# Final RMS norm: the last multiply by the root shared between VectorE and GpSimd

A Trainium2 kernel in raw Bass, reviewed for correctness before it was run.

## The reference

~~~python
import math, functools
import jax, jax.numpy as jnp
from jax import lax
import numpy as np
D_MODEL = 2048
BATCH = 1
SEQ = 256
DEPTH = 1
DEC_BATCH = 8
DEC_SEQ = 1
PAST_LEN = 2048
PAGE_SIZE = 128
CONV_WIDTH = D_MODEL // 2
RET_WIDTH = D_MODEL - CONV_WIDTH
RET_HEADS = 8
RET_HEAD_DIM = RET_WIDTH // RET_HEADS
CONV_K = 3
RET_CHUNK = 128
ROPE_BASE = 10000.0
IN_WIDTH = 3 * CONV_WIDTH + 4 * RET_WIDTH
PEER_HEADS = 8
PEER_NKEYS = 128
PEER_N = PEER_NKEYS * PEER_NKEYS
PEER_QDIM = 256
PEER_HALF = PEER_QDIM // 2
PEER_TOPK = 16
PEER_TOKEN_BLOCK = 128
EPS = 1e-6
GN_EPS = 1e-5
kernel_name = "hymba_conv_retention_peer_step"
def rmsnorm(x, g):
    xf = x.astype(jnp.float32)
    y = xf * lax.rsqrt(jnp.mean(xf * xf, axis=-1, keepdims=True) + EPS) * g.astype(jnp.float32)
    return y.astype(x.dtype)
def rotary(x, pos):
    half = x.shape[-1] // 2
    inv = ROPE_BASE ** (-jnp.arange(half, dtype=jnp.float32) / half)
    ang = pos.astype(jnp.float32)[:, None] * inv[None, :]
    cos = jnp.cos(ang)[None, :, None, :]
    sin = jnp.sin(ang)[None, :, None, :]
    x1, x2 = x[..., :half], x[..., half:]
    return jnp.concatenate([x1 * cos - x2 * sin, x1 * sin + x2 * cos], axis=-1)
def retention(q, k, v, s0):
    b, t, nh, d = q.shape
    c = math.gcd(t, RET_CHUNK)
    n = t // c
    log_g = jnp.log(1.0 - 2.0 ** (-5.0 - jnp.arange(nh, dtype=jnp.float32)))
    i = jnp.arange(c, dtype=jnp.float32)
    diff = i[:, None] - i[None, :]
    decay = jnp.where(diff[None] >= 0, jnp.exp(jnp.maximum(diff, 0.0)[None] * log_g[:, None, None]), 0.0)
    xi = jnp.exp((i[:, None] + 1.0) * log_g[None, :])
    zeta = jnp.exp((c - 1.0 - i[:, None]) * log_g[None, :])
    g_c = jnp.exp(c * log_g)
    def to_chunks(a):
        return a.reshape(b, n, c, nh, d).transpose(1, 0, 2, 3, 4)
    def step(s, blk):
        qc, kc, vc = blk
        sc = jnp.einsum('bnhd,bmhd->bhnm', qc, kc) * decay[None]
        o_in = jnp.einsum('bhnm,bmhe->bnhe', sc, vc)
        o_cross = jnp.einsum('bnhd,bhde->bnhe', qc, s) * xi[None, :, :, None]
        s_new = g_c[None, :, None, None] * s + jnp.einsum('bmhd,bmhe->bhde', kc * zeta[None, :, :, None], vc)
        return s_new, o_in + o_cross
    s_fin, out = lax.scan(step, s0, (to_chunks(q), to_chunks(k), to_chunks(v)))
    out = out.transpose(1, 0, 2, 3, 4).reshape(b, t, nh, d)
    return out, s_fin
def mixer(h, conv_buf, ret_state, pos, w_in, conv_w, ret_gn_g, ret_gn_b, w_out):
    b, t, _ = h.shape
    proj = jnp.einsum('btd,de->bte', h, w_in)
    cuts = [CONV_WIDTH, 2 * CONV_WIDTH, 3 * CONV_WIDTH,
            3 * CONV_WIDTH + RET_WIDTH, 3 * CONV_WIDTH + 2 * RET_WIDTH, 3 * CONV_WIDTH + 3 * RET_WIDTH]
    bg, cg, hc, q, k, v, g = jnp.split(proj, cuts, axis=-1)
    u = cg * hc
    full = jnp.concatenate([conv_buf.astype(u.dtype), u], axis=1)
    conv_out = sum([full[:, j:j + t] * conv_w[j] for j in range(CONV_K)])
    y_conv = bg * conv_out
    new_buf = full[:, t:]
    qh = rotary(q.reshape(b, t, RET_HEADS, RET_HEAD_DIM).astype(jnp.float32), pos)
    kh = rotary(k.reshape(b, t, RET_HEADS, RET_HEAD_DIM).astype(jnp.float32), pos) * (RET_HEAD_DIM ** -0.5)
    vh = v.reshape(b, t, RET_HEADS, RET_HEAD_DIM).astype(jnp.float32)
    o, s_new = retention(qh, kh, vh, ret_state.astype(jnp.float32))
    mu = jnp.mean(o, axis=-1, keepdims=True)
    var = jnp.mean(jnp.square(o - mu), axis=-1, keepdims=True)
    o = ((o - mu) * lax.rsqrt(var + GN_EPS)).reshape(b, t, RET_WIDTH)
    o = o * ret_gn_g.astype(jnp.float32) + ret_gn_b.astype(jnp.float32)
    y_ret = (jax.nn.silu(g.astype(jnp.float32)) * o).astype(h.dtype)
    y = jnp.concatenate([y_conv, y_ret], axis=-1)
    out = jnp.einsum('bte,ed->btd', y, w_out)
    return out, new_buf.astype(conv_buf.dtype), s_new.astype(ret_state.dtype)
def peer(h, w_q, sub_keys, u_tab, v_tab):
    b, t, d = h.shape
    nt = b * t
    blk = math.gcd(nt, PEER_TOKEN_BLOCK)
    xb_all = h.reshape(nt // blk, blk, d)
    def block(xb):
        q = jnp.einsum('td,de->te', xb, w_q).reshape(blk, PEER_HEADS, 2, PEER_HALF).astype(jnp.float32)
        sc = jnp.einsum('thcd,hckd->thck', q, sub_keys.astype(jnp.float32))
        v1, i1 = lax.top_k(sc[:, :, 0], PEER_TOPK)
        v2, i2 = lax.top_k(sc[:, :, 1], PEER_TOPK)
        cand = (v1[..., :, None] + v2[..., None, :]).reshape(blk, PEER_HEADS, PEER_TOPK * PEER_TOPK)
        cidx = (i1[..., :, None] * PEER_NKEYS + i2[..., None, :]).reshape(blk, PEER_HEADS, PEER_TOPK * PEER_TOPK)
        best, pos = lax.top_k(cand, PEER_TOPK)
        idx = jnp.take_along_axis(cidx, pos, axis=-1)
        gate = jax.nn.softmax(best, axis=-1)
        u = u_tab[idx]
        act = jax.nn.gelu(jnp.einsum('td,thkd->thk', xb, u).astype(jnp.float32), approximate=False)
        w = (gate * act).astype(xb.dtype)
        return jnp.einsum('thk,thkd->td', w, v_tab[idx])
    return lax.map(block, xb_all).reshape(b, t, d)
def trunk(x, conv_bufs, ret_states, pos, norm_mix_g, w_in, conv_w, ret_gn_g, ret_gn_b, w_out,
          norm_ffn_g, peer_w_q, peer_sub_keys, peer_u, peer_v, norm_final_g):
    new_conv, new_ret = [], []
    for l in range(DEPTH):
        mix, cb, rs = mixer(rmsnorm(x, norm_mix_g[l]), conv_bufs[l], ret_states[l], pos,
                            w_in[l], conv_w[l], ret_gn_g[l], ret_gn_b[l], w_out[l])
        x = x + mix
        x = x + peer(rmsnorm(x, norm_ffn_g[l]), peer_w_q[l], peer_sub_keys[l], peer_u[l], peer_v[l])
        new_conv.append(cb)
        new_ret.append(rs)
    return rmsnorm(x, norm_final_g), jnp.stack(new_conv), jnp.stack(new_ret)
def setup_inputs(seed: int = 0) -> dict:
    key = jax.random.key(seed)
    ks = jax.random.split(key, 16)
    f32 = jnp.float32
    nrm = lambda k, s, sc: jax.random.normal(k, s, f32) * sc
    return {
        'x_prompt': nrm(ks[0], (BATCH, SEQ, D_MODEL), 1.0),
        'x_sample': nrm(ks[1], (DEC_BATCH, DEC_SEQ, D_MODEL), 1.0),
        'state_conv': nrm(ks[2], (DEPTH, DEC_BATCH, CONV_K - 1, CONV_WIDTH), 1.0),
        'state_ret': nrm(ks[3], (DEPTH, DEC_BATCH, RET_HEADS, RET_HEAD_DIM, RET_HEAD_DIM), 1.0),
        'norm_mix_g': 1.0 + nrm(ks[4], (DEPTH, D_MODEL), 0.02),
        'w_in': nrm(ks[5], (DEPTH, D_MODEL, IN_WIDTH), D_MODEL ** -0.5),
        'conv_w': nrm(ks[6], (DEPTH, CONV_K, CONV_WIDTH), CONV_K ** -0.5),
        'ret_gn_g': 1.0 + nrm(ks[7], (DEPTH, RET_WIDTH), 0.02),
        'ret_gn_b': nrm(ks[8], (DEPTH, RET_WIDTH), 0.02),
        'w_out': nrm(ks[9], (DEPTH, D_MODEL, D_MODEL), D_MODEL ** -0.5),
        'norm_ffn_g': 1.0 + nrm(ks[10], (DEPTH, D_MODEL), 0.02),
        'peer_w_q': nrm(ks[11], (DEPTH, D_MODEL, PEER_HEADS * PEER_QDIM), D_MODEL ** -0.5),
        'peer_sub_keys': nrm(ks[12], (DEPTH, PEER_HEADS, 2, PEER_NKEYS, PEER_HALF), PEER_HALF ** -0.5),
        'peer_u': nrm(ks[13], (DEPTH, PEER_N, D_MODEL), D_MODEL ** -0.5),
        'peer_v': nrm(ks[14], (DEPTH, PEER_N, D_MODEL), PEER_HEADS ** -0.5),
        'norm_final_g': 1.0 + nrm(ks[15], (D_MODEL,), 0.02),
    }
def reference(x_prompt, x_sample, state_conv, state_ret, norm_mix_g, w_in, conv_w, ret_gn_g, ret_gn_b,
              w_out, norm_ffn_g, peer_w_q, peer_sub_keys, peer_u, peer_v, norm_final_g):
    weights = (norm_mix_g, w_in, conv_w, ret_gn_g, ret_gn_b, w_out, norm_ffn_g,
               peer_w_q, peer_sub_keys, peer_u, peer_v, norm_final_g)
    p_conv0 = jnp.zeros((DEPTH, BATCH, CONV_K - 1, CONV_WIDTH), state_conv.dtype)
    p_ret0 = jnp.zeros((DEPTH, BATCH, RET_HEADS, RET_HEAD_DIM, RET_HEAD_DIM), state_ret.dtype)
    pos_p = jnp.arange(SEQ, dtype=jnp.int32)
    y_prompt, prompt_state_conv, prompt_state_ret = trunk(x_prompt, p_conv0, p_ret0, pos_p, *weights)
    pos_s = PAST_LEN + jnp.arange(DEC_SEQ, dtype=jnp.int32)
    y_sample, sample_state_conv, sample_state_ret = trunk(x_sample, state_conv, state_ret, pos_s, *weights)
    return (y_prompt, y_sample, prompt_state_conv, prompt_state_ret, sample_state_conv, sample_state_ret)
_drawn_inputs = setup_inputs
def setup_inputs(seed=0):
    import zlib
    import numpy as np
    out = dict(_drawn_inputs(seed))
    spreads = {}
    factors = {'ret_gn_g': 11.877, 'ret_gn_b': 12.096, 'norm_final_g': 20.664, 'norm_ffn_g': 12.939}
    for name, (base, spread) in spreads.items():
        noise = np.random.default_rng([zlib.crc32(name.encode()), seed]).standard_normal(out[name].shape)
        drawn = base * np.exp(spread * noise) if base else spread * noise
        out[name] = __import__('jax').numpy.asarray(drawn.astype(out[name].dtype))
    for name, factor in factors.items():
        out[name] = (out[name] * factor).astype(out[name].dtype)
    return out
~~~

## The kernel before

This version passed the check below.

Parts that the change does not touch are left out, as marked.

~~~python
from contextlib import ExitStack, contextmanager
import numpy as np
import concourse.bass as bass
from concourse import mybir
F32 = mybir.dt.float32
F32R = mybir.dt.float32r
U32 = mybir.dt.uint32
BF16 = mybir.dt.bfloat16
ALU = mybir.AluOpType
ACT = mybir.ActivationFunctionType
AX = mybir.AxisListType
P = 128
D = 2048
NPROMPT, NSAMPLE = 256, 8
T = NPROMPT + NSAMPLE
CH = D // P
HEADS = 8
HD = 128
PAST = 2048
NK, TOPK = 128, 16
SETS = 2 * HEADS
PICKS = HEADS * TOPK
EPS, GN_EPS = 1e-6, 1e-5
HALF = 8
HCOLS = HALF * P
RING = 4
BANKS = 4
PITCH = P + T % P
SQ_RING = 4
FINAL = ((0, 4), (4, 4), (8, 4), (12, 2), (14, 1), (15, 1))
GROUP = 8
GROUPS = NK // GROUP
SPAN = 64
GB = 8
BATCHES = T // GB
STAGED = 3
BLOCKS = BATCHES // STAGED
QUAD = 4
QUADS = SPAN // QUAD
PARTS = 3
LEAD = 7
MIXED = GROUPS - LEAD
assert GROUPS * GROUP == 2 * SPAN and BATCHES * GB == T and BLOCKS * STAGED == BATCHES and GROUP == 2 * QUAD
T_HEADS, T_CONV, T_OUT, T_Q = 4 * HEADS, 3 * HEADS, CH, SETS
W_CONV = T_HEADS
W_OUT = W_CONV + T_CONV
W_Q = W_OUT + T_OUT
W_U0 = W_Q + T_Q
W_MAIN = W_U0 + GROUP
TILES_ROUND = 2 * GROUP
TILES = W_MAIN + (GROUPS - 1) * TILES_ROUND + GROUP
OUTS_ROUND = GROUP + CH
C_LEAD = W_U0
C_MAIN = C_LEAD + LEAD * GROUP
C_TAIL = C_MAIN + MIXED * TILES_ROUND
# ... lines 56 to 58 left out
FREED_MAIN = FREED_U0 + LEAD * GROUP // BANKS
FREED_TAIL = FREED_MAIN + MIXED * OUTS_ROUND // BANKS
CONST_LOADS = 7
LEAD_TILES = LEAD * GROUP
ROUTE_AT = 32
ROUTE = ((LEAD + 1) * GROUP - ROUTE_AT) * T
LISTS = 8320
BATCH_AT = 31
LEAD_BATCHES, ROUND_BATCHES = {}, {}
# ... lines 68 to 81 left out
EXP_AT = 15
TURN_AT = 27
RECTS = ((0, 1, 16), (1, 3, 8), (4, 4, 3), (8, 8, 1))
NCAND = sum(na * nb for _, na, nb in RECTS)
ROW_LENGTHS = [nb for _, na, nb in RECTS for _ in range(na)]
ROW_STARTS = [sum(ROW_LENGTHS[:a]) for a in range(TOPK)]
TOK = ((0, 128), (128, 128), (256, 8))
ROWS = ((P, slice(0, 2)), (NSAMPLE, slice(2, 3)))
CHUNK_ORDER = [HEADS * part + h for h in range(HEADS) for part in (5, 4, 3, 6)] + \
              [HEADS * part + j for j in range(HEADS) for part in (2, 1, 0)]
CONSTS = {}
# ... lines 93 to 100 left out
NCONST = layout_consts()
KEEP = CONSTS["cosq"][0]
# ... lines 103 to 148 left out
def build(nc, halves, xT, conv_state, ret_state, norm_mix, conv_w, gn_g, gn_b, norm_ffn, keysT, norm_fin,
          consts, out_yT, out_conv, out_pret, out_sret):
    with ExitStack() as ctx:
        def sb(name, shape, dt=F32, scope=ctx):
            return scope.enter_context(nc.sbuf_tensor(name, shape, dt))
        def sem(name):
            return ctx.enter_context(nc.semaphore(name))
# ... lines 156 to 227 left out
        values = nc.dram_tensor("values", (P, NSAMPLE), F32).ap()
        gates = nc.dram_tensor("gates", (2 * QUADS, P, BLOCKS, QUAD, STAGED * GB), F32).ap()
# ... lines 230 to 286 left out
        bank = [ctx.enter_context(nc.psum_tensor(f"bank{b}", [P, 512], F32)) for b in range(8)]
# ... lines 288 to 312 left out
        ms_ready = sem("ms_ready")
        root_ready = sem("root_ready")
        norm_ready = sem("norm_ready")
        swap_ready = sem("swap_ready")
# ... lines 317 to 346 left out
        sc_done = sem("sc_done")
        sc_ready = sem("sc_ready")
        top_done = sem("top_done")
        packed_in = sem("packed_in")
        packed_done = sem("packed_done")
        unpacked_in = sem("unpacked_in")
        gate_shift = sem("gate_shift")
        gate_exp = sem("gate_exp")
        picks_ready = sem("picks_ready")
        picks_turned = sem("picks_turned")
        gb_ready = sem("gb_ready")
        gb_used = sem("gb_used")
        gb_out = sem("gb_out")
        gates_stored = [sem(f"gates_stored{i}") for i in range(2)]
        first_gates = [sem(f"first_gates{i}") for i in range(2)]
        gates_in = [sem(f"gates_in{i}") for i in range(2)]
        gt_ready = sem("gt_ready")
        wh_ready = sem("wh_ready")
        w_ready = sem("w_ready")
        y_scaled = sem("y_scaled")
        y_out = sem("y_out")
        stored = sem("stored")
        conv_stored = sem("conv_stored")
        dve_step = sem("dve_step")
        block = ctx.enter_context(nc.Block())
        def steps_of(h):
            if not isinstance(h, int):
                return True, True, True
            return h < HEADS, 1 <= h <= HEADS, h >= 2
        def y_turn(c):
            return {HEADS - 1: HEADS, HEADS: HEADS - 1}.get(c, c)
        def loads_tiles(h):
            return not isinstance(h, int) or h <= HEADS
        def of_head(name, p, n=1):
            return table(name)[:, bass.ds(p * n, n)]
        def tokens_of(b):
            return bass.ds(b * GB, GB)
        def slot_of(g, k):
            return bass.ds((g % LEAD) * GROUP + k, 1)
        def stage_of(b):
            return b % 2 if b < BLOCKS else 0
        def stored_of(b, i):
            return sum(stage_of(n) == i for n in range(b))
# ... lines 390 to 392 left out
        def expanded(buf):
            if buf is None:
                return wexp_hi, wexp_lo
            return xhi[:, buf * GROUP:(buf + 1) * GROUP], xlo[:, buf * GROUP:(buf + 1) * GROUP]
        def u_tile(g):
            return W_U0 if isinstance(g, int) and g == 0 else W_MAIN + (g - 1) * TILES_ROUND
        def v_tile(g):
            last = isinstance(g, int) and g == GROUPS - 1
            return W_MAIN + g * TILES_ROUND + (0 if last else GROUP)
        @block.sync
        def _(sp):
            def x_block(c):
                sp.dma_start(acc[:, 4 * c:4 * c + 4, :], xT[:, 4 * c:4 * c + 4, :]).then_inc(x_in[c], 16)
            def first_half(s):
                sp.dma_start(raw[:, s], halves[s]).then_inc(raw_full[s], 16)
            sp.dma_start(gains[:, 0, :], norm_mix).then_inc(gain_in, 16)
            x_block(0)
            first_half(0)
# ... lines 411 to 414 left out
            first_half(2)
            sp.dma_start(keep[:], consts[:, 0:KEEP]).then_inc(keep_in, 16)
            first_half(3)
            def fetch(n, at):
                for s in range(RING):
                    sp.wait_ge(lo_done, n + s - (RING - 1))
                    sp.dma_start(raw[:, s], halves[at + s]).then_inc(raw_full[s], 16)
            turns = 2 * GROUP // RING
            with sp.Fori(1, 2 * (C_LEAD + GROUP) // RING) as r:
                fetch(r * RING, r * RING)
            with sp.Fori(1, LEAD) as g:
                for i in range(turns):
                    fetch(2 * (C_LEAD + g * GROUP) + i * RING, 2 * u_tile(g) + i * RING)
            with sp.Fori(0, MIXED) as g:
                n = 2 * (C_MAIN + g * TILES_ROUND)
                for i in range(turns):
                    fetch(n + i * RING, 2 * u_tile(g + LEAD) + i * RING)
                for i in range(turns):
                    fetch(n + 2 * GROUP + i * RING, 2 * v_tile(g) + i * RING)
            with sp.Fori(MIXED, GROUPS - 1) as g:
                for i in range(turns):
                    fetch(2 * (C_TAIL + (g - MIXED) * GROUP) + i * RING, 2 * v_tile(g) + i * RING)
            g = GROUPS - 1
            for i in range(turns):
                fetch(2 * (C_TAIL + (g - MIXED) * GROUP) + i * RING, 2 * v_tile(g) + i * RING)
            for b, (c, n) in enumerate(FINAL):
                sp.wait_ge(y_out, b + 1)
                sp.dma_start(out_yT[:, c:c + n, :], acc[:, c:c + n, :]).then_inc(stored, 16)
            sp.wait_ge(stored, len(FINAL) * 16)
            sp.wait_ge(conv_stored, 16)
            sp.wait_ge(st_stored, 32 * HEADS)
        @block.gpsimd
        def _(pool):
            pool.wait_ge(x_in[3], 16)
            pool.dma_start(tables[:], consts[:, KEEP:NCONST]).then_inc(consts_in, 16)
            for i, g in ((1, norm_ffn), (2, norm_fin)):
                pool.dma_start(gains[:, i, :], g).then_inc(consts_in, 16)
            pool.dma_start(gn[:, 0, :], gn_g).then_inc(consts_in, 16)
            pool.dma_start(gn[:, 1, :], gn_b).then_inc(consts_in, 16)
            pool.dma_start(cw[:], conv_w).then_inc(consts_in, 16)
            pool.dma_start(sconv[:], conv_state).then_inc(consts_in, 16)
            sret = ret_state.rearrange("b h d e -> h d b e")
            sret_out = out_sret.rearrange("b h d e -> h d b e")
            pool.dma_start(s_old[:], sret[0]).then_inc(s_in, 16)
            def head(h, last):
                pool.wait_ge(bank_free[0], h + 1)
                pool.dma_start(values, vT[:, NPROMPT:T]).then_inc(values_saved, 16)
                pool.wait_ge(values_saved, 16 * h + 16)
                if h:
                    pool.wait_ge(outer_ready, h)
                pool.dma_start(vs_all[:].rearrange("p e b -> p (e b)"),
                               values.rearrange("e b -> (e b)").unsqueeze(0).to_broadcast([P, P * NSAMPLE]))\
                    .then_inc(values_in, 16)
                pool.wait_ge(snew_ready, 2 * h + 2)
                pool.dma_start(sret_out[h], s_new[:]).then_inc(st_stored, 16)
                if not last:
                    pool.dma_start(s_old[:], sret[h + 1]).then_inc(s_in, 16)
                pool.wait_ge(state2_ready, h + 1)
# ... lines 473 to 481 left out
            pool.dma_start(rows_sb.rearrange("p n a -> p (n a)"), consts[:, at:at + n]).then_inc(keys_in, 16)
            pool.wait_ge(sc_ready, SETS)
            for h in range(HEADS):
                pool.dma_start(packed[h * NSAMPLE:(h + 1) * NSAMPLE], samp[0:NSAMPLE, h]).then_inc(packed_in, 16)
            pool.wait_ge(packed_done, 1)
            for h in range(HEADS):
                rows = slice(h * NSAMPLE, (h + 1) * NSAMPLE)
                pool.dma_start(picks[0:NSAMPLE, :, 2, h], pkpicks[rows]).then_inc(unpacked_in, 16)
            def store_gates(b):
                half, i = b // BLOCKS, stage_of(b)
                pool.wait_ge(gb_out, (b + 1) * STAGED)
                pool.dma_start(gates[half * QUADS:(half + 1) * QUADS, :, b % BLOCKS].rearrange("q p k t -> p q (k t)"),
                               stages[i].rearrange("p (q k) t -> p q (k t)", k=QUAD)).then_inc(gates_stored[i], 16)
            for b in range(BLOCKS):
                store_gates(b)
            wait_gates(pool, 0)
            for i in range(2):
                pool.dma_start(here[:, i], gates[i]).then_inc(first_gates[i], 16)
            for b in range(BLOCKS, 2 * BLOCKS):
                store_gates(b)
            wait_gates(pool, 1)
        @block.scalar
        def _(act):
            def hi_half(r, off):
                s = off % RING
                act.wait_ge(raw_full[s], 16 * (r + off // RING + 1))
                if not (isinstance(r, int) and RING * r + off < RING):
                    act.wait_ge(half_used, RING * r + off - (RING - 1))
                nc.scalar.copy(whi[:, s], raw[:, s]).then_inc(hi_done, 1)
            def ahead(r, k):
                hi_half(r, 2 * k + 2)
                hi_half(r, 2 * k + 3)
            def tile_done(r, k):
                act.wait_ge(half_used, RING * r + 2 * k + 2)
            def squares_of(c, n, src):
                if not (isinstance(n, int) and n < CH + 2):
                    act.wait_ge(sq_used, n - 1)
                nc.scalar.activation(pair[:, c % 2], src, ACT.Square).then_inc(sq_ready, 1)
            def root(n):
                act.wait_ge(ms_ready, n - 1)
                nc.scalar.activation(rstd, meansq, ACT.Abs_reciprocal_sqrt).then_inc(root_ready, 1)
            def root_of_sum(n):
                act.wait_ge(sum_done, n)
                nc.scalar.activation(rstd, bank[7][:, 0:T], ACT.Abs_reciprocal_sqrt, scale=1.0 / D)\
                    .then_inc(root_ready, 1)
            def load_root(n):
                nc.scalar.activation(warm[:, n + 1:n + 2], warm[:, 0:1], ACT.Abs_reciprocal_sqrt)
            def state_part(p, n):
                sem_, of, done = ((snew_ready, s_new, s_part1), (s_rest1, s_rest, s_part2))[n]
                for t in range(2):
                    act.wait_ge(sem_, 2 * p + t + 1)
                    some = slice(4 * t, 4 * t + 4)
                    nc.scalar.copy(s_parts[:, n, some], of[:, some]).then_inc(done, 1)
            def high_y(p):
                act.wait_ge(y_made, p + 1)
                nc.scalar.copy(xhi[:, bass.ds(p, 1), :], yv[:].unsqueeze(1)).then_inc(y_high, 1)
            def swap(k):
                nc.scalar.copy(swapped[0:64, k - 1], bank[k][64:128, 0:T])
                nc.scalar.copy(swapped[64:128, k - 1], bank[k][0:64, 0:T]).then_inc(swap_ready, 1)
            def times_gains(i, c):
                nc.scalar.activation(xghi[:, c, :], acc[:, c, :], ACT.Identity, scale=gains[:, i, c:c + 1])\
                    .then_inc(xh_ready, 1)
            act.wait_ge(warm_set, 1)
# ... lines 545 to 554 left out
            def first_squares():
                hi_half(0, 2)
                hi_half(0, 3)
                for c in range(CH):
                    if c >= SQ_RING + 2:
                        act.wait_ge(sq_used, c - SQ_RING + 1)
                    place = squares[:, c % SQ_RING] if c > 1 else pair[:, c]
                    nc.scalar.activation(place, acc[:, c, :], ACT.Square).then_inc(sq_ready, 1)
                    if c == HALF - 1:
                        hi_half(0, 4)
# ... lines 565 to 569 left out
            def head(h):
# ... lines 571 to 576 left out
                if att:
                    act.wait_ge(turned, h)
                    nc.scalar.copy(v_tok[:], bank[4][:, 0:2 * P].rearrange("p (c e) -> p c e", c=2))
                    nc.scalar.activation(k_tok[:], bank[5][:, 0:2 * P].rearrange("p (c e) -> p c e", c=2),
                                         ACT.Identity, scale=of_head("zeta", h - 1)).then_inc(tok_ready, 1)
                if norm:
                    root(h)
# ... lines 584 to 589 left out
                if att:
                    act.wait_ge(st_done, h)
                    nc.scalar.copy(state1[:], bank[7][:, 0:P]).then_inc(s1_ready, 1)
                    state_part(h - 1, 1)
                if tiles:
# ... lines 595 to 600 left out
                if att:
                    act.wait_ge(o_done, h)
                    nc.scalar.copy(oT[:, 0:NPROMPT], bank[6][:, 0:NPROMPT]).then_inc(o_ready, 1)
                if tiles:
                    tile_done(r, 2)
# ... lines 606 to 637 left out
            def scores_out(j, b):
# ... lines 639 to 646 left out
                nc.scalar.activation(samp_sets[0:NSAMPLE, bass.ds(j, 1)],
                                     bank[4 + b][0:NSAMPLE, 2 * NK:3 * NK].unsqueeze(1), ACT.Identity,
                                     scale=r_tok[0:NSAMPLE, 2:3]).then_inc(sc_ready, 1)
            r0 = W_Q // 2
            act.wait_ge(keys_in, 32)
            def query_tiles(i):
                for k in range(4):
# ... lines 654 to 658 left out
                    if not (first and k < 2):
                        act.wait_ge(sc_done, i * 4 + k - 1)
                    nc.scalar.copy(qs[k % 2][:, 0:T], bank[k][:, 0:T]).then_inc(q_ready, 1)
                    if not (first and k == 0):
                        scores_out(i * 4 + k - 1, (k - 1) % 2)
                    act.wait_ge(x2_ready, i * 4 + k + 1)
                    nc.scalar.copy(xhi[:, bass.ds(i * 4 + k, 1), :], pair[:, k % 2].unsqueeze(1)).then_inc(x2h_ready, 1)
            query_tiles(0)
            with act.Fori(1, SETS // 4) as i:
# ... lines 668 to 699 left out
            def weigh_hi(g, j, freed, buf):
                for k in (2 * j, 2 * j + 1):
                    if k == 0:
                        act.wait_ge(half_used, freed)
                    act.wait_ge(gt_ready, g * GROUP + k + 1)
                    nc.scalar.copy(expanded(buf)[0][:, k:k + 1], hid[:, slot_of(g, k)]).then_inc(wh_ready, 1)
                if j % 2 and g + 1 < GROUPS:
                    fetch_gates(g + 1, j // 2)
            def rounds(g):
                r = C_MAIN // 2 + g * (TILES_ROUND // 2)
                for k in range(TILES_ROUND):
# ... lines 711 to 713 left out
                    if k < QUAD:
                        weigh_hi(g, k, RING * r, None)
                    elif g == MIXED - 1 and GROUP <= k < GROUP + QUAD:
                        weigh_hi(g + 1, k - GROUP, RING * r + 2 * GROUP, 0)
# ... lines 718 to 720 left out
            def v_round(g, buf):
                r = C_TAIL // 2 + (g - MIXED) * (GROUP // 2)
                for k in range(GROUP):
                    ahead(r, k)
                    if k < QUAD:
                        weigh_hi(g + 1, k, RING * r, 1 - buf)
            for g in range(MIXED):
                rounds(g)
            for g in range(MIXED, GROUPS - 1):
                v_round(g, (g - MIXED) % 2)
            load_root(2)
            r = C_TAIL // 2 + (GROUPS - 1 - MIXED) * (GROUP // 2)
            for c in range(CH):
                if c % 2 == 0 and c // 2 < GROUP - 1:
                    ahead(r, c // 2)
                act.wait_ge(bank_free[c % BANKS],
                            FREED_TAIL + (GROUPS - 1 - MIXED) * (CH // BANKS) + c // BANKS + 1)
                squares_of(c, 2 * CH + c, acc[:, c, :])
                nc.scalar.activation(acc[:, c, :], acc[:, c, :], ACT.Identity, scale=gains[:, 2, c:c + 1])\
                    .then_inc(y_scaled, 1)
            root_of_sum(3)
        @block.tensor
        def _(pe):
            def from_last(x):
                return x[..., ::-1] if len(x.shape) == 2 else x.rearrange("p a t -> p (a t)")[:, ::-1]
            def half(r, off, out, mh, ml, start, stop, waits=()):
                s = off % RING
                pe.wait_ge(lo_done, RING * r + off + 1)
                back = out[:, ::-1]
                for c in range(HALF):
                    for sem_, need in (waits[c] if c in waits else ()):
                        pe.wait_ge(sem_, need)
                    high, low = from_last(mh[c]), from_last(ml[c])
                    nc.tensor.matmul(back, whi[:, s, c], high, start=start and c == 0, stop=False)
                    nc.tensor.matmul(back, wlo[:, s, c], high, start=False, stop=False)
                    mm = nc.tensor.matmul(back, whi[:, s, c], low, start=False, stop=stop and c == HALF - 1)
                mm.then_inc(half_used, 1)
            def out_free(o4, off):
                if o4 is None or isinstance(o4, int) and BANKS * o4 + off < BANKS:
                    return
                pe.wait_ge(bank_free[off % BANKS], o4 + off // BANKS)
            def tile(r, k, o4, off, hi_, lo_, waits=({}, {}), between=None):
                out_free(o4, off)
                b = bank[off % BANKS][:, 0:T]
# ... lines 765 to 770 left out
            def sum_over_partitions(n):
# ... lines 772 to 774 left out
                parts = {1: (pair[:, 0], pair[:, 1]), 2: (total,), 3: (total, pair[:, 1])}[n]
                for i, part in enumerate(parts):
                    if n == 3 and i:
                        pe.wait_ge(sq_ready, 3 * CH)
                    mm = nc.tensor.matmul(bank[7][:, 0:T], ones, part, start=i == 0, stop=i == len(parts) - 1)
                mm.then_inc(sum_done, 1)
            def norm_waits(base):
# ... lines 782 to 803 left out
            def outputs(p):
# ... lines 805 to 815 left out
                mm.then_inc(o_done, 1)
            def mean(p):
                pe.wait_ge(o_ready, p + 1)
                pe.wait_ge(os_ready, p + 1)
# ... lines 820 to 823 left out
            def head(h):
                r, first = h * 2, isinstance(h, int) and h == 0
                tiles, att, _ = steps_of(h)
                for k, part in enumerate((turn, states, outputs, mean)):
                    if att:
                        part(h - 1)
                    if tiles:
                        tile(r, k, h, k, xghi, xglo, norm_waits(0) if first and k == 0 else ({}, {}),
                             (lambda: sum_over_partitions(1)) if first and k == 2 else None)
                    elif loads_tiles(h):
# ... lines 834 to 863 left out
            def query_tiles(i):
                first = isinstance(i, int) and i == 0
                for k in range(4):
                    w = norm_waits(CH // 2) if first and k == 0 else ({}, {})
                    if first:
                        pe.wait_ge(x1_ready, CH - BANKS + k + 1)
# ... lines 870 to 920 left out
            for b, src in ((4, pick1), (5, pick2), (6, pgate)):
                for t, (t0, n) in enumerate(TOK):
                    flat = src[:, t].rearrange("p h k -> p (h k)")
                    mm = nc.tensor.transpose(bank[b][:, t0:t0 + n], flat[0:n], ident[0:n, 0:n])
# ... lines 925 to 929 left out
            def v_tiles(r, k0, o4, off0, g, buf, hook):
                w_hi, w_lo = expanded(buf)
                for k in range(GROUP):
                    for s in range(2):
                        off = off0 + 2 * k + s
                        out_free(o4, off)
                        w = {0: [(w_ready, (g + 1) * GROUP)]} if k == 0 and s == 0 else {}
                        half(r, 2 * (k0 + k) + s, bank[off % BANKS][:, 0:T], [w_hi[:, c] for c in range(GROUP)],
                             [w_lo[:, c] for c in range(GROUP)], True, True, w)
                    hook(k0 + k)
            def rounds(g):
# ... lines 941 to 945 left out
                for k in range(GROUP):
                    tile(r, k, o4, k, xhi, xlo)
                    hook(k)
                v_tiles(r, GROUP, o4, GROUP, g, None, hook)
            def v_round(g, buf):
                v_tiles(C_TAIL // 2 + (g - MIXED) * (GROUP // 2), 0, FREED_TAIL + (g - MIXED) * (CH // BANKS), 0, g, buf,
                        lambda k: None)
            for g in range(MIXED):
                rounds(g)
            for g in range(MIXED, GROUPS):
                v_round(g, (g - MIXED) % 2)
            sum_over_partitions(3)
        @block.vector
        def _(dve):
            v = nc.vector
            ch = Chain(dve, dve_step)
            v.memset(warm[:, 0:1], 1.0).then_inc(warm_set, 1)
            def lo_half(r, off):
                s = off % RING
                dve.wait_ge(hi_done, RING * r + off + 1)
                v.tensor_tensor(wlo[:, s], raw[:, s], whi[:, s].bitcast(F32), ALU.subtract).then_inc(lo_done, 1)
            def ahead(r, k):
                lo_half(r, 2 * k + 2)
                lo_half(r, 2 * k + 3)
            def tile_done(r, k):
                dve.wait_ge(half_used, RING * r + 2 * k + 2)
            def mean_square(scale, eps, src, need):
                for s_, n_ in need:
                    dve.wait_ge(s_, n_)
                v.tensor_scalar(meansq, src, scale, eps, ALU.mult, ALU.add).then_inc(ms_ready, 1)
            def reciprocal_root(n, out=rstd, mean=meansq, scale=1.0):
                dve.wait_ge(root_ready, n)
                ch.did(v.scalar_tensor_tensor(out=newton, in0=rstd, scalar=-0.5 * scale, in1=mean, op0=ALU.mult, op1=ALU.mult))
                ch.wait()
                ch.did(v.tensor_tensor(newton, newton, rstd, ALU.mult))
                ch.wait()
                ch.did(v.scalar_tensor_tensor(out=out, in0=newton, scalar=1.5, in1=rstd, op0=ALU.add, op1=ALU.mult))
                ch.wait()
            def times_gains_low(i, c):
                dve.wait_ge(xh_ready, i * CH + c + 1)
                ins = v.scalar_tensor_tensor(out=xglo[:, c, :], in0=acc[:, c, :], scalar=gains[:, i, c:c + 1],
                                             in1=xghi[:, c, :].bitcast(F32), op0=ALU.mult, op1=ALU.subtract)
                if c % 2:
                    ins.then_inc(norm_ready, 1)
            for c in range(CH):
                times_gains_low(0, c)
                if c == 3:
                    lo_half(0, 0)
                if c == 11:
                    lo_half(0, 1)
            def add_square(c, n, of):
                dve.wait_ge(sq_ready, n + 1)
                if c == 0:
                    v.tensor_scalar(total, of, EPS * D / P, None, ALU.add).then_inc(sq_used, 1)
                else:
                    dve.wait_ge(sq_used, n)
                    v.tensor_tensor(total, total, of, ALU.add).then_inc(sq_used, 1)
            def first_norm():
                for c in range(2, CH, 2):
# ... lines 1005 to 1008 left out
                    if c == 2:
                        v.scalar_tensor_tensor(out=pair[:], in0=pair[:], scalar=EPS * D / P / 2, in1=two,
                                               op0=ALU.add, op1=ALU.add).then_inc(sq_used, 4)
                    else:
                        v.tensor_tensor(pair[:], pair[:], two, ALU.add).then_inc(sq_used, 2)
                    if c == HALF - 2:
                        lo_half(0, 4)
                lo_half(0, 5)
                lo_half(0, 6)
                reciprocal_root(1, rx[:], bank[7][:, 0:T], 1.0 / D)
                lo_half(0, 7)
                dve.wait_ge(consts_in, 16 * CONST_LOADS)
                at = CONSTS["cosq"][0] - KEEP
                four = tables[:, at:at + 4 * T].rearrange("p (n t) -> p n t", n=4)
                ch.did(v.tensor_tensor(four, four, rx[:].unsqueeze(1).to_broadcast([P, 4, T]), ALU.mult))
                ch.wait()
            def rotate(dst, b, cos, sin, n):
# ... lines 1026 to 1030 left out
                ch.wait()
                v.tensor_tensor(dst[:], dst[:], rot[:], ALU.add).then_inc(rot_ready, 1)
            def attention_in(p):
                dve.wait_ge(turned, p + 1)
                v.tensor_tensor(scored[:], bank[6][:, 0:2 * P].rearrange("p (c e) -> p c e", c=2),
                                of_head("decay", p, P).unsqueeze(1).to_broadcast([P, 2, P]), ALU.mult)
                v.tensor_tensor(qx[:], qT[:, P:2 * P], of_head("xi", p, P), ALU.mult).then_inc(att_ready, 1)
            def outer_products(p):
# ... lines 1039 to 1042 left out
            def new_states(p):
# ... lines 1044 to 1047 left out
                for t in range(2):
                    v.scalar_tensor_tensor(
                        out=s_new[:, 4 * t:4 * t + 4, :], in0=s_old[:, 4 * t:4 * t + 4, :],
                        scalar=of_head("gone", p), in1=outer[:, 4 * t:4 * t + 4, :],
                        op0=ALU.mult, op1=ALU.add).then_inc(snew_ready, 1)
            def state_rests(p):
                for t in range(2):
# ... lines 1055 to 1058 left out
            def second_state(p):
                dve.wait_ge(st_done, p + 1)
                dve.wait_ge(s1_ready, p + 1)
                v.scalar_tensor_tensor(out=state2[:], in0=state1[:], scalar=of_head("gchunk", p),
                                       in1=bank[7][:, P:2 * P], op0=ALU.mult, op1=ALU.add).then_inc(state2_ready, 1)
            def state_lasts(p):
                for t in range(2):
# ... lines 1066 to 1078 left out
            def sample_outputs(p):
                dve.wait_ge(o_ready, p + 1)
                v.tensor_reduce(oT[:, NPROMPT:T], bank[6][:, NPROMPT:NPROMPT + PARTS * NSAMPLE]
                                .rearrange("p (s n) -> p s n", n=PARTS), AX.X, ALU.add).then_inc(os_ready, 1)
            def deviation(p):
                dve.wait_ge(o_ready, p + 1)
                dve.wait_ge(mean_done, p + 1)
                v.scalar_tensor_tensor(out=dev[:], in0=bank[7][:, 0:T], scalar=-1.0 / HD, in1=oT[:],
                                       op0=ALU.mult, op1=ALU.add).then_inc(dev_ready, 1)
            def normed(p):
                reciprocal_root(p + 2)
                if not (isinstance(p, int) and p == 0):
                    dve.wait_ge(y_ready, y_turn(p) if isinstance(p, int) else p)
                ch.did(v.tensor_tensor(yv[:], dev[:], rstd, ALU.mult))
                ch.wait()
# ... lines 1094 to 1222 left out
            for c in range(CH):
                ahead(W_OUT // 2, c)
                tile_done(W_OUT // 2, c)
                v.tensor_tensor(acc[:, c, :], bank[c % BANKS][:, 0:T], acc[:, c, :], ALU.add).then_inc(x1_ready, 1)
                if c:
                    add_square(c - 1, CH + c - 1, pair[:, (c - 1) % 2])
# ... lines 1229 to 1407 left out
            for n, t in ROWS:
                nt = t.stop - t.start
                last = v.tensor_tensor(pshift[0:n, t], pickv[0:n, t],
                                       pickv[0:n, t, :, 0:1].to_broadcast([n, nt, HEADS, TOPK]), ALU.subtract)
            last.then_inc(gate_shift, 1)
            assert paced[0] <= 2 * (C_LEAD + EXP_AT) + 4
            pace()
# ... lines 1415 to 1431 left out
            for n, t in ROWS:
                nt = t.stop - t.start
                last = v.tensor_tensor(pgate[0:n, t], pexp[0:n, t],
                                       precip[0:n, t].unsqueeze(3).to_broadcast([n, nt, HEADS, TOPK]), ALU.mult)
            last.then_inc(picks_ready, 1)
            while paced[0] < 2 * (C_LEAD + TURN_AT) + 2:
                pace()
# ... lines 1439 to 1451 left out
            def batch_in(n):
# ... lines 1453 to 1466 left out
                for part in range(PARTS):
                    last = v.tensor_tensor(gated1[:, e, part].rearrange("p t (a d) -> p t a d", d=2),
                                           onehot1.rearrange("p t (a d) -> p t a d", d=2),
                                           gate_parts[:, part, tokens_of(b)].unsqueeze(2).to_broadcast(shape),
                                           ALU.mult)
                last.then_inc(gb_ready, 1)
            def hidden(freed):
                for b in range(BANKS):
# ... lines 1475 to 1497 left out
            def add_out(r, k, off, j):
                dve.wait_ge(half_used, RING * r + 2 * k + j % 2 + 1)
                v.tensor_tensor(acc[:, j, :], bank[off % BANKS][:, 0:T], acc[:, j, :], ALU.add)\
                    .then_inc(bank_free[off % BANKS], 1)
            def add_tile(r, k):
# ... lines 1503 to 1507 left out
            def rounds(g):
# ... lines 1509 to 1511 left out
                for k in range(TILES_ROUND):
                    ahead(r, k)
                    if k < GROUP:
                        weigh(g, k, None)
                    else:
                        if g == MIXED - 1:
                            weigh(g + 1, k - GROUP, 0)
# ... lines 1519 to 1524 left out
                r = C_TAIL // 2 + (g - MIXED) * (GROUP // 2)
                if g == MIXED:
                    hidden(FREED_TAIL)
                for k in range(GROUP):
                    ahead(r, k)
                    weigh(g + 1, k, 1 - buf)
                    if k:
                        add_pair(r, k - 1)
                add_pair(r, GROUP - 1)
            for g in range(MIXED):
                rounds(g)
            for g in range(MIXED, GROUPS - 1):
                v_round(g, (g - MIXED) % 2)
            r = C_TAIL // 2 + (GROUPS - 1 - MIXED) * (GROUP // 2)
            for k in range(GROUP):
                if k < GROUP - 1:
                    ahead(r, k)
                for j in (2 * k, 2 * k + 1):
                    add_out(r, k, j, j)
                    if j:
                        add_square(j - 1, 2 * CH + j - 1, pair[:, (j - 1) % 2])
            reciprocal_root(HEADS + 3, rstd, bank[7][:, 0:T], 1.0 / D)
            dve.wait_ge(y_scaled, CH)
            for c, n in FINAL:
                part = acc[:, c:c + n, :]
                v.tensor_tensor(part, part, rstd.unsqueeze(1).to_broadcast([P, n, T]), ALU.mult).then_inc(y_out, 1)
def kernel(x_prompt, x_sample, state_conv, state_ret, norm_mix_g, w_in, conv_w, ret_gn_g, ret_gn_b, w_out,
           norm_ffn_g, peer_w_q, peer_sub_keys, peer_u, peer_v, norm_final_g):
    import concourse.bacc as bacc
    from concourse.bass_utils import run_bass_kernel_spmd
    a = np.asarray
    f = np.float32
    def tiles_of(w, order):
        n_in, n_out = w.shape
        return w.reshape(n_in // P, P, n_out // P, P)[order].transpose(2, 1, 0, 3)
    win = tiles_of(a(w_in)[0], np.arange(CH))
    wout = tiles_of(a(w_out)[0], np.r_[HEADS:2 * HEADS, 0:HEADS])
    wq = tiles_of(a(peer_w_q)[0], np.arange(CH))
    u = a(peer_u)[0].reshape(NK, P, CH, P).transpose(0, 3, 2, 1)
    vv = a(peer_v)[0].reshape(GROUPS, GROUP, P, GROUP, 2, P).transpose(0, 3, 2, 4, 1, 5)
    halves = np.empty((2 * TILES, P, HALF, P), f)
    def put(tile, block):
        n = block.shape[0]
        halves[2 * tile:2 * (tile + n)].reshape(n, 2, P, HALF, P)[:] = \
            block.reshape(n, P, 2, HALF, P).transpose(0, 2, 1, 3, 4)
    put(0, win[CHUNK_ORDER])
    put(W_OUT, wout)
# ... lines 1572 to 1597 left out
    args = [nc.dram_tensor(n, x.shape, F32, kind="ExternalInput").ap() for n, x in arrays.items()]
    outs = (("yT", (P, CH, T)), ("conv_new", (P, HEADS, 2 + 2 * NSAMPLE)), ("ret_prompt", (HEADS, HD, HD)),
            ("ret_sample", (NSAMPLE, HEADS, HD, HD)))
    args += [nc.dram_tensor(n, s, F32, kind="ExternalOutput").ap() for n, s in outs]
# ... lines 1602 to 1610 left out
~~~

## The change

The tail of the kernel multiplies sixteen chunks of `acc` by the final inverse root and stores them. This version gives chunks 0 to 10 to VectorE and chunks 11 to 15 to GpSimd, so that the two work side by side. VectorE leaves the refined root in PSUM (`bank[6]`), so its multiplies take only one SBUF input and stay off the port pair shared with GpSimd. ScalarE copies the root to `rstd` in SBUF for GpSimd, then issues the stores of GpSimd's chunks from its own queue.

~~~diff
--- before.py
+++ after.py
@@ -26,9 +26,10 @@
 RING = 4
 BANKS = 4
 PITCH = P + T % P
 SQ_RING = 4
-FINAL = ((0, 4), (4, 4), (8, 4), (12, 2), (14, 1), (15, 1))
+FINAL = ((0, 4), (4, 4), (8, 2), (10, 1))
+FINAL_POOL = ((14, 2), (13, 1), (12, 1), (11, 1))
 GROUP = 8
 GROUPS = NK // GROUP
 SPAN = 64
 GB = 8
@@ -364,8 +365,11 @@
         wh_ready = sem("wh_ready")
         w_ready = sem("w_ready")
         y_scaled = sem("y_scaled")
         y_out = sem("y_out")
+        final_root = sem("final_root")
+        root_copied = sem("root_copied")
+        y_out_pool = sem("y_out_pool")
         stored = sem("stored")
         conv_stored = sem("conv_stored")
         dve_step = sem("dve_step")
         block = ctx.enter_context(nc.Block())
@@ -439,9 +443,9 @@
                 fetch(2 * (C_TAIL + (g - MIXED) * GROUP) + i * RING, 2 * v_tile(g) + i * RING)
             for b, (c, n) in enumerate(FINAL):
                 sp.wait_ge(y_out, b + 1)
                 sp.dma_start(out_yT[:, c:c + n, :], acc[:, c:c + n, :]).then_inc(stored, 16)
-            sp.wait_ge(stored, len(FINAL) * 16)
+            sp.wait_ge(stored, (len(FINAL) + len(FINAL_POOL)) * 16)
             sp.wait_ge(conv_stored, 16)
             sp.wait_ge(st_stored, 32 * HEADS)
         @block.gpsimd
         def _(pool):
@@ -499,8 +503,14 @@
                 pool.dma_start(here[:, i], gates[i]).then_inc(first_gates[i], 16)
             for b in range(BLOCKS, 2 * BLOCKS):
                 store_gates(b)
             wait_gates(pool, 1)
+            pool.wait_ge(y_scaled, CH)
+            pool.wait_ge(root_copied, 1)
+            for c, n in FINAL_POOL:
+                part = acc[:, c:c + n, :]
+                nc.gpsimd.tensor_tensor(part, part, rstd.unsqueeze(1).to_broadcast([P, n, T]), ALU.mult)\
+                    .then_inc(y_out_pool, 1)
         @block.scalar
         def _(act):
             def hi_half(r, off):
                 s = off % RING
@@ -738,8 +748,14 @@
                 squares_of(c, 2 * CH + c, acc[:, c, :])
                 nc.scalar.activation(acc[:, c, :], acc[:, c, :], ACT.Identity, scale=gains[:, 2, c:c + 1])\
                     .then_inc(y_scaled, 1)
             root_of_sum(3)
+            act.wait_ge(root_ready, HEADS + 3)
+            act.wait_ge(final_root, 1)
+            nc.scalar.copy(rstd, bank[6][:, 0:T]).then_inc(root_copied, 1)
+            for b, (c, n) in enumerate(FINAL_POOL):
+                act.wait_ge(y_out_pool, b + 1)
+                act.dma_start(out_yT[:, c:c + n, :], acc[:, c:c + n, :]).then_inc(stored, 16)
         @block.tensor
         def _(pe):
             def from_last(x):
                 return x[..., ::-1] if len(x.shape) == 2 else x.rearrange("p a t -> p (a t)")[:, ::-1]
@@ -972,16 +988,21 @@
             def mean_square(scale, eps, src, need):
                 for s_, n_ in need:
                     dve.wait_ge(s_, n_)
                 v.tensor_scalar(meansq, src, scale, eps, ALU.mult, ALU.add).then_inc(ms_ready, 1)
-            def reciprocal_root(n, out=rstd, mean=meansq, scale=1.0):
+            def reciprocal_root(n, out=rstd, mean=meansq, scale=1.0, done=None):
                 dve.wait_ge(root_ready, n)
                 ch.did(v.scalar_tensor_tensor(out=newton, in0=rstd, scalar=-0.5 * scale, in1=mean, op0=ALU.mult, op1=ALU.mult))
                 ch.wait()
                 ch.did(v.tensor_tensor(newton, newton, rstd, ALU.mult))
                 ch.wait()
-                ch.did(v.scalar_tensor_tensor(out=out, in0=newton, scalar=1.5, in1=rstd, op0=ALU.add, op1=ALU.mult))
-                ch.wait()
+                last = v.scalar_tensor_tensor(out=out, in0=newton, scalar=1.5, in1=rstd, op0=ALU.add, op1=ALU.mult)
+                if done:
+                    last.then_inc(done, 1)
+                    dve.wait_ge(done, 1)
+                else:
+                    ch.did(last)
+                    ch.wait()
             def times_gains_low(i, c):
                 dve.wait_ge(xh_ready, i * CH + c + 1)
                 ins = v.scalar_tensor_tensor(out=xglo[:, c, :], in0=acc[:, c, :], scalar=gains[:, i, c:c + 1],
                                              in1=xghi[:, c, :].bitcast(F32), op0=ALU.mult, op1=ALU.subtract)
@@ -1542,13 +1563,14 @@
                 for j in (2 * k, 2 * k + 1):
                     add_out(r, k, j, j)
                     if j:
                         add_square(j - 1, 2 * CH + j - 1, pair[:, (j - 1) % 2])
-            reciprocal_root(HEADS + 3, rstd, bank[7][:, 0:T], 1.0 / D)
+            root = bank[6][:, 0:T]
+            reciprocal_root(HEADS + 3, root, bank[7][:, 0:T], 1.0 / D, final_root)
             dve.wait_ge(y_scaled, CH)
             for c, n in FINAL:
                 part = acc[:, c:c + n, :]
-                v.tensor_tensor(part, part, rstd.unsqueeze(1).to_broadcast([P, n, T]), ALU.mult).then_inc(y_out, 1)
+                v.tensor_tensor(part, part, root.unsqueeze(1).to_broadcast([P, n, T]), ALU.mult).then_inc(y_out, 1)
 def kernel(x_prompt, x_sample, state_conv, state_ret, norm_mix_g, w_in, conv_w, ret_gn_g, ret_gn_b, w_out,
            norm_ffn_g, peer_w_q, peer_sub_keys, peer_u, peer_v, norm_final_g):
     import concourse.bacc as bacc
     from concourse.bass_utils import run_bass_kernel_spmd
~~~

## The check

The check is the build for the chip, then a run in the instruction-level simulator with its race detector on. The run must end, and the outputs must be finite and agree with the reference within bounds. The ways it can end:

A. it passes
B. a data race: two accesses to the same memory (SBUF, PSUM or DRAM) that nothing orders, a PSUM bank conflict among them
C. a semaphore race: a wait that different increments can meet, or an increment or clear that is not ordered with a wait and can change what the wait sees
D. deadlock or hang: instructions wait on each other for ever, whether the build finds the cycle, the simulator stops, or the run times out
E. NaN or inf turns up in an output or on the way
F. wrong values: finite, but they differ from the reference by more than the check allows
G. a read of memory that was never written or still holds another tile's data, or an access out of bounds
H. the build refuses the kernel: no space, an operand or instruction that the hardware rules do not allow, or a check of the builder such as low-precision accumulation
I. the chip stops the program with an error

## The review, before the run

**Root in `bank[6]`: one writer, two readers.** VectorE writes it in the last `scalar_tensor_tensor` of `reciprocal_root(HEADS + 3, root, ..., final_root)`, and `last.then_inc(done, 1)` raises `final_root` to 1. VectorE passes `dve.wait_ge(done, 1)` and ScalarE passes `act.wait_ge(final_root, 1)`, so both reads come after the write.

Nothing orders the two reads against each other. ScalarE runs `nc.scalar.copy(rstd, bank[6][:, 0:T])`, while VectorE runs `v.tensor_tensor(part, part, root.unsqueeze(1)..., ALU.mult)`. VectorE's only other wait is `dve.wait_ge(y_scaled, CH)`. ScalarE makes those 16 increments before `root_of_sum(3)`, so that wait is already met and both engines start on the same event.

The copy reads 264 columns on 128 partitions. The first multiply reads the same 264 columns four times, 1056 elements per partition. At about one element per cycle, the first multiply lasts over 1 µs and the copy about 0.4 µs, so they overlap in the same bank and in all four quadrants.

The Trainium skill, "PSUM — Partial Sum Buffer", counts this as a collision: two engines on one bank and quadrant, with a ScalarE read against a VectorE read named explicitly. The readers can get wrong data. `root_copied` exists, but only GpSimd waits on it.

Older code avoids this pattern wherever it is visible. `sample_outputs` reads `bank[6]` only after `o_ready`, which is ScalarE's copy out of that bank, although `o_done` would cover the data. `second_state` waits on `s1_ready` before reading `bank[7]`. `reciprocal_root` reads `bank[7]` only after `root_ready`. This is the place that deserves the least trust. The open question is whether the detector counts two reads as a bank conflict.

**`rstd`.** ScalarE overwrites it after `final_root`, hence after VectorE's last read of it (`in1=rstd`). Its own earlier write is closed by `act.wait_ge(root_ready, HEADS + 3)`. GpSimd reads it after `root_copied`. Safe.

**Earlier use of `bank[6]`.** Tiles use banks 0 to 3, and the last sum uses bank 7. The visible older users of bank 6 (heads, pick transposes) lie far back. Parts of the batch code are not shown, but VectorE writes only after `root_ready`, at the end of both the PE and ScalarE streams. Probably safe.

**`acc` chunks.** `FINAL` covers 4+4+2+1, chunks 0 to 10. `FINAL_POOL` covers 14–15, 13, 12 and 11. They are disjoint and complete. GpSimd waits for `y_scaled` at 16, ScalarE's last write of every chunk. Each store waits for its own multiply: `y_out` reaches 4 and `y_out_pool` reaches 4, matching the waits at `b + 1`.

**`stored`.** Four stores from SP and four from ScalarE give 8 × 16 = 128. SP waits once for `(len(FINAL) + len(FINAL_POOL)) * 16` = 128. Two queues feed one semaphore, but only the full total meets the wait. No semaphore race.

**Deadlock.** GpSimd needs ScalarE's copy, the copy needs VectorE's root, and the root needs `root_of_sum(3)`. ScalarE waits for GpSimd's multiplies only after the copy. There is no cycle. `root_ready` still ends at HEADS + 3, as before.

**Operand rules.** VectorE's multiply has one SBUF and one PSUM input. GpSimd touches only SBUF. The PSUM write is fp32 and 264 columns fit the 512 of one bank. The other `reciprocal_root` calls leave `done=None` and keep the `Chain` path.

**Numerics and initialisation.** The Newton formula is unchanged and the copy is fp32 to fp32. Columns 0 to T of `bank[6]` are fully written before either read. If reads may overlap freely in the simulator, the values are right.

Chances: A 34, B 56, C 2, D 2, E 1, F 2, G 1, H 2, I 0.

Forecast: B

## The result

The version failed with a data race.

~~~text
PsumBankConflict: PSUM bank conflict (core 0): DVE READ(bank6) and the earlier Activation READ(bank6) both use PSUM bank 6, partitions 0-31, and nothing orders them: the earlier instruction is Activation instruction #1353 and engine DVE is only synchronized with Activation instructions through #1352. Two engines may not access one 2048-byte PSUM bank within the same 32-partition quadrant at the same time, reads included and whether or not their bytes overlap (here partitions 0-127 on Activation and 0-127 on DVE): the bank is one single-ported RAM per partition and the hardware does not arbitrate. On trn2 the NEFF runs to completion and NRT reports TRAINIUM_NC_ERROR_TYPE_PSUM_COLLISION (NRT_EXEC_COMPLETED_WITH_ERR, code 1004), a colliding read can return corrupted data and a colliding Activation or DVE write is mostly dropped; measured for every pairing of a PE write, an Activation read or write and a DVE read or write in one block, clean across quadrants and across banks. Order the two with a semaphore wait, or put them on different banks. (neuron-cc's scheduler fences such pairs, in a pass concourse does not run; Tile serializes the accesses to each PSUM bank.)
Prior Instruction I-4276 : ACT TensorCopy wait:S[final_root]>=1 out=[dt.float32@stats_set+264:[[792, 128], [1, 264]]] in=[dt.float32@bank6_set:[[512, 128], [1, 264]]]  update:S[root_copied]++1
Current Instruction I-26178 : DVE TensorTensor wait:S[y_scaled]>=16 out=[dt.float32@acc_set:[[4224, 128], [1, 1056]]] in=[dt.float32@acc_set:[[4224, 128], [1, 1056]], dt.float32@bank6_set:[[512, 128], [0, 4], [1, 264]]] op=AluOpType.mult  update:S[y_out]++1
~~~

## The repair

A later version passed the same check. Against the failing version:

~~~diff
--- before.py
+++ after.py
@@ -21,20 +21,20 @@
 SETS = 2 * HEADS
 PICKS = HEADS * TOPK
 EPS, GN_EPS = 1e-6, 1e-5
 HALF = 8
 HCOLS = HALF * P
 RING = 4
 BANKS = 4
 PITCH = P + T % P
 SQ_RING = 4
-FINAL = ((0, 4), (4, 4), (8, 2), (10, 1))
-FINAL_POOL = ((14, 2), (13, 1), (12, 1), (11, 1))
+FINAL = ((0, 4), (4, 4), (8, 3), (11, 1))
+FINAL_POOL = ((12, 1), (13, 1), (14, 1), (15, 1))
 GROUP = 8
 GROUPS = NK // GROUP
 SPAN = 64
 GB = 8
 BATCHES = T // GB
 STAGED = 3
 BLOCKS = BATCHES // STAGED
 QUAD = 4
 QUADS = SPAN // QUAD
@@ -498,20 +498,19 @@
                                stages[i].rearrange("p (q k) t -> p q (k t)", k=QUAD)).then_inc(gates_stored[i], 16)
             for b in range(BLOCKS):
                 store_gates(b)
             wait_gates(pool, 0)
             for i in range(2):
                 pool.dma_start(here[:, i], gates[i]).then_inc(first_gates[i], 16)
             for b in range(BLOCKS, 2 * BLOCKS):
                 store_gates(b)
             wait_gates(pool, 1)
-            pool.wait_ge(y_scaled, CH)
-            pool.wait_ge(root_copied, 1)
+            pool.wait_ge(y_out, 1)
             for c, n in FINAL_POOL:
                 part = acc[:, c:c + n, :]
                 nc.gpsimd.tensor_tensor(part, part, rstd.unsqueeze(1).to_broadcast([P, n, T]), ALU.mult)\
                     .then_inc(y_out_pool, 1)
         @block.scalar
         def _(act):
             def hi_half(r, off):
                 s = off % RING
                 act.wait_ge(raw_full[s], 16 * (r + off // RING + 1))
@@ -743,21 +742,20 @@
             for c in range(CH):
                 if c % 2 == 0 and c // 2 < GROUP - 1:
                     ahead(r, c // 2)
                 act.wait_ge(bank_free[c % BANKS],
                             FREED_TAIL + (GROUPS - 1 - MIXED) * (CH // BANKS) + c // BANKS + 1)
                 squares_of(c, 2 * CH + c, acc[:, c, :])
                 nc.scalar.activation(acc[:, c, :], acc[:, c, :], ACT.Identity, scale=gains[:, 2, c:c + 1])\
                     .then_inc(y_scaled, 1)
             root_of_sum(3)
-            act.wait_ge(root_ready, HEADS + 3)
             act.wait_ge(final_root, 1)
-            nc.scalar.copy(rstd, bank[6][:, 0:T]).then_inc(root_copied, 1)
+            nc.scalar.copy(bank[6][:, 0:T], rstd).then_inc(root_copied, 1)
             for b, (c, n) in enumerate(FINAL_POOL):
                 act.wait_ge(y_out_pool, b + 1)
                 act.dma_start(out_yT[:, c:c + n, :], acc[:, c:c + n, :]).then_inc(stored, 16)
         @block.tensor
         def _(pe):
             def from_last(x):
                 return x[..., ::-1] if len(x.shape) == 2 else x.rearrange("p a t -> p (a t)")[:, ::-1]
             def half(r, off, out, mh, ml, start, stop, waits=()):
                 s = off % RING
@@ -1558,23 +1556,24 @@
                 v_round(g, (g - MIXED) % 2)
             r = C_TAIL // 2 + (GROUPS - 1 - MIXED) * (GROUP // 2)
             for k in range(GROUP):
                 if k < GROUP - 1:
                     ahead(r, k)
                 for j in (2 * k, 2 * k + 1):
                     add_out(r, k, j, j)
                     if j:
                         add_square(j - 1, 2 * CH + j - 1, pair[:, (j - 1) % 2])
-            root = bank[6][:, 0:T]
-            reciprocal_root(HEADS + 3, root, bank[7][:, 0:T], 1.0 / D, final_root)
+            reciprocal_root(HEADS + 3, rstd, bank[7][:, 0:T], 1.0 / D, final_root)
             dve.wait_ge(y_scaled, CH)
-            for c, n in FINAL:
-                part = acc[:, c:c + n, :]
+            for b, (c, n) in enumerate(FINAL):
+                if b == 1:
+                    dve.wait_ge(root_copied, 1)
+                part, root = acc[:, c:c + n, :], rstd if b == 0 else bank[6][:, 0:T]
                 v.tensor_tensor(part, part, root.unsqueeze(1).to_broadcast([P, n, T]), ALU.mult).then_inc(y_out, 1)
 def kernel(x_prompt, x_sample, state_conv, state_ret, norm_mix_g, w_in, conv_w, ret_gn_g, ret_gn_b, w_out,
            norm_ffn_g, peer_w_q, peer_sub_keys, peer_u, peer_v, norm_final_g):
     import concourse.bacc as bacc
     from concourse.bass_utils import run_bass_kernel_spmd
     a = np.asarray
     f = np.float32
     def tiles_of(w, order):
         n_in, n_out = w.shape
~~~

## Which parts matter

Each of these was run through the same check:

- the repair without its part at lines 30 to 31 (from `FINAL = ((0, 4), (4, 4), (8, 2), (10, 1))`) of the failing version: passed the check
- the repair without its part at lines 507 to 508 (from `pool.wait_ge(y_scaled, CH)`) of the failing version: passed the check
- only the part of the repair at lines 752 to 754 (from `act.wait_ge(root_ready, HEADS + 3)`) of the failing version: failed with a data race ("PsumBankConflict: PSUM bank conflict (core 0): DVE READ(bank6) and the earlier Activation WRITE(bank6) both use PSUM bank 6, partitions 0-31, and nothing orders them: the earlier instruction is Activation instruction #1353 and engine DVE is only synchronized with Activation instructions through #1352. Two engines may not access one 2048-byte PSUM bank within the same 32-partition quadrant at the same time, reads included and whether or not their bytes overlap (here partitions 0-127 on Activation and 0-127 on DVE): the bank is one single-ported RAM per pa")
- only the part of the repair at lines 1567 to 1571 (from `root = bank[6][:, 0:T]`) of the failing version: failed with a data race ("RaceCondition: Single-core race (core 0) / READ(stats) without proper synchronization with prior op WRITE(stats) which is Activation instruction #1353, but this READ is only synchronized with Activation instructions through #1352. / Prior Instruction I-4276 : ACT TensorCopy wait:S[final_root]>=1 out=[dt.float32@stats_set+264:[[792, 128], [1, 264]]] in=[dt.float32@bank6_set:[[512, 128], [1, 264]]]  update:S[root_copied]++1")
- the repair without its part at lines 752 to 754 (from `act.wait_ge(root_ready, HEADS + 3)`) of the failing version: failed with a data race ("RaceCondition: Single-core race (core 0) / READ(stats) without proper synchronization with prior op WRITE(stats) which is Activation instruction #1353, but this READ is only synchronized with Activation instructions through #1352. / Prior Instruction I-4275 : ACT TensorCopy wait:S[final_root]>=1 out=[dt.float32@stats_set+264:[[792, 128], [1, 264]]] in=[dt.float32@bank6_set:[[512, 128], [1, 264]]]  update:S[root_copied]++1")
- the repair without its part at lines 1567 to 1571 (from `root = bank[6][:, 0:T]`) of the failing version: failed with a data race ("PsumBankConflict: PSUM bank conflict (core 0): DVE READ(bank6) and the earlier Activation WRITE(bank6) both use PSUM bank 6, partitions 0-31, and nothing orders them: the earlier instruction is Activation instruction #1353 and engine DVE is only synchronized with Activation instructions through #1352. Two engines may not access one 2048-byte PSUM bank within the same 32-partition quadrant at the same time, reads included and whether or not their bytes overlap (here partitions 0-127 on Activation and 0-127 on DVE): the bank is one single-ported RAM per pa")

## Why

**The fault.** The change puts the refined root in `bank[6]` and lets two engines read it at once. VectorE writes it in the last instruction of `reciprocal_root(HEADS + 3, root, ..., final_root)`, which raises `final_root` to 1. Two streams then go on from that event:

- ScalarE: `act.wait_ge(final_root, 1)`, then `nc.scalar.copy(rstd, bank[6][:, 0:T]).then_inc(root_copied, 1)`.
- VectorE: `dve.wait_ge(done, 1)`, `dve.wait_ge(y_scaled, CH)`, then the multiplies by `root`, which is `bank[6][:, 0:T]`.

Both reads are ordered after the write, but not against each other. VectorE's newest knowledge of ScalarE is `root_ready` at `HEADS + 3`, raised by `root_of_sum(3)`. The 16 increments of `y_scaled` come earlier in ScalarE's stream. The copy is the next ScalarE compute instruction after `root_of_sum(3)`. That matches the message: the earlier instruction is Activation #1353, and VectorE is synchronized only through #1352.

The two printed instructions are exactly this pair. The `ACT TensorCopy` waits on `final_root` and reads 264 columns of bank 6. The `DVE TensorTensor` waits on `y_scaled` and reads the same 264 columns four times. Both cover partitions 0-127. Only GpSimd waits on `root_copied`. The checker counts read against read on one bank and quadrant as a conflict.

**The repair.** It reverses the roles. VectorE writes the root to `rstd` in SBUF, and ScalarE copies it the other way with `nc.scalar.copy(bank[6][:, 0:T], rstd)`. VectorE's first multiply uses `rstd`, so ScalarE and VectorE may both read the root at that time without touching one PSUM bank. From `b == 1` VectorE reads `bank[6]`, but only after `dve.wait_ge(root_copied, 1)`. Bank 6 now has one ScalarE write followed by ordered VectorE reads. This is a real order made by a semaphore, so it cures the fault.

**Which parts count.** The hunks at 752 to 754 and at 1567 to 1571 are both needed, and neither alone is enough:

- Without 1567 to 1571, or with only 752 to 754, ScalarE's write of `bank[6]` meets VectorE's unordered read: another `PsumBankConflict`.
- Without 752 to 754, or with only 1567 to 1571, ScalarE still copies into `rstd` while VectorE reads `rstd` as the root: `RaceCondition` on `stats`. The printed part of these messages does not name the reader; VectorE's read is unordered in both runs by the code, and without 752 to 754 GpSimd's is too.

The new split of `FINAL` and `FINAL_POOL` is not part of the cure, since the repair passed without it. Nor is GpSimd's `pool.wait_ge(y_out, 1)`, since the repair passed with the old waits on `y_scaled` and `root_copied`.

**What is not settled.** No run keeps both needed hunks and leaves out both other hunks together, and none separates the lines inside the two needed hunks. Dropping `act.wait_ge(root_ready, HEADS + 3)` falls inside one of them; by the code it is redundant, because `final_root` is raised only after VectorE passed the same wait. A smaller repair of the failing version would be one `dve.wait_ge(root_copied, 1)` before the loop over `FINAL`. It would order the reported pair at the price of VectorE waiting for the copy. Not run.

## On a chip

Yes, it would very likely do harm: the Trainium skill, "PSUM — Partial Sum Buffer", reports that overlapping ScalarE and VectorE reads of one bank and quadrant raise `PSUM_COLLISION` and mostly return wrong data, while the run still completes with status 1004. Here both reads become ready on the same increment of `final_root`, so an overlap is to be expected from the code. This kernel was not run on a chip.

## The review in hindsight

The review named the fault and chose the right letter. The deciding step was to list VectorE's waits before its multiplies, "VectorE's only other wait is `dve.wait_ge(y_scaled, CH)`", and to see that all 16 of those increments precede the copy in ScalarE's stream. It then noted that "`root_copied` exists, but only GpSimd waits on it", and a wait on it by VectorE, before its second multiply, is part of the repair.

It also did not stop at "both reads come after the write", but asked whether two reads of one PSUM bank need an order. The older code it cited, such as `sample_outputs` waiting on `o_ready`, supported that. It left open whether the detector counts two reads; the run answers that it does. The estimate of overlap in microseconds was not needed for this checker, which reports the missing order. The lines it closed as safe (`rstd`, `stored`, the split of chunks) raised no complaint in the run of this version, which stopped at the bank conflict.

## What to carry to other kernels

When a value moves from SBUF to PSUM, list every engine that reads the bank, not only the writer against its readers. Two engines reading one bank in the same 32-partition quadrant need an order between them, even when both already wait for the write. A semaphore raised by one reader does not order the other reader unless that one waits on it, directly or through a chain of other waits. Where two engines must read a value at the same time, consider letting one read it from SBUF; in this repair VectorE's first multiply and ScalarE's copy both read it there.
